# A change to a kernel

A Trainium2 kernel in raw Bass. Each change is traced through the code before it is run; then its result is given, and at the end why.

## The inputs

From the reference program:

~~~python
D_MODEL = 1024
BATCH = 1
SEQ = 256
DEPTH = 2
N_A_LAYERS = DEPTH // 2
N_B_LAYERS = DEPTH - N_A_LAYERS
D_FF = 2816
A_HEADS = 8
A_KEY_DIM = 128
A_VAL_DIM = D_MODEL // A_HEADS
A_FORGET_DIM = A_HEADS * A_KEY_DIM
A_VAL_WIDTH = A_HEADS * A_VAL_DIM
A_IN_WIDTH = 2 * A_FORGET_DIM + 2 * A_VAL_WIDTH
A_CHUNK = 64
B_WINDOWS = (128, 512, 2048)
B_DILATIONS = (1, 4, 16)
B_GROUPS = 3
B_HEADS = 16
B_HEAD_DIM = D_MODEL // B_HEADS
B_QKV_WIDTH = B_GROUPS * B_HEADS * B_HEAD_DIM
B_BLOCK = 128
NUM_BUCKETS = 32
MAX_DISTANCE = 2048
EPS = 1e-6
N_A_LAYERS_2 = DEPTH // 2
N_B_LAYERS_2 = DEPTH - N_A_LAYERS_2
HEAD_DIM = 64
SB_HEADS = D_MODEL // HEAD_DIM
SWA_Q_HEADS = D_MODEL // HEAD_DIM
SWA_KV_HEADS = 4
SWA_GROUP = SWA_Q_HEADS // SWA_KV_HEADS
WINDOW = 128
Q_BLOCK = 128
ROPE_THETA = 10000.0
RMS_EPS = 1e-6
FFN_RES_SCALE = 0.5
_drawn_inputs = setup_inputs
def setup_inputs(seed=0):
    out = dict(first_inputs(seed))
    for name, value in second_inputs(seed + 1).items():
        if name != "x":
            out[name + "_2"] = value
    return out
def setup_inputs(seed=0):
    import zlib
    import numpy as np
    out = dict(_drawn_inputs(seed))
    spreads = {}
    factors = {'k_gain': 3.381,
     'b_q_gain': 3.607,
     'ffn1_norm_2': 6.31,
     'mix_norm_2': 4.928,
     'ffn2_norm_2': 7.312,
     'kv_norm_2': 8.0,
     'swa_sinks_2': 166.074,
     'final_norm_2': 23.987}
    for name, (base, spread) in spreads.items():
        noise = np.random.default_rng([zlib.crc32(name.encode()), seed]).standard_normal(out[name].shape)
        drawn = base * np.exp(spread * noise) if base else spread * noise
        out[name] = __import__('jax').numpy.asarray(drawn.astype(out[name].dtype))
    for name, factor in factors.items():
        out[name] = (out[name] * factor).astype(out[name].dtype)
    return out
~~~

## The kernel

This version passes the check below. Parts that the changes do not touch are left out, as marked.

~~~python
import math
from contextlib import ExitStack
import numpy as np
import concourse.bass as bass
from concourse import mybir
ALU = mybir.AluOpType
ACT = mybir.ActivationFunctionType
AX = mybir.AxisListType
F32 = mybir.dt.float32
F32R = mybir.dt.float32r
I32 = mybir.dt.int32
P = 128
T = 256
D = 1024
KC = D // P
# ... lines 16 to 22 left out
GATE_MIN = 2.0 ** -60
GATE_MAX_IN = 60.0 * math.log(2.0)
NEG = -1e30
HEADS = 16
HD = 64
GROUPS = 3
# ... lines 29 to 34 left out
A_HEADS = 8
# ... lines 36 to 103 left out
def build_program(nc, io, upto=None):
# ... lines 105 to 176 left out
    ROW = 3 * P
# ... lines 178 to 180 left out
    bias_rows = sb("bias_rows", [P, GROUPS, ROW], F32, spare)
# ... lines 182 to 200 left out
    lb = sb("lb", [P, A_HEADS])
    oml = sb("oml", [P, A_HEADS])
    ln_oml = sb("ln_oml", [P, A_HEADS])
    lbt = sb("lbt", [P, 4, A_HEADS])
# ... lines 205 to 244 left out
    ps = ctx.enter_context(nc.psum_tensor("ps", [P, 8, 2 * T], F32))
# ... lines 246 to 268 left out
    lb_exp = sem("lb_exp")
    lb_ready = sem("lb_ready")
    eps_ready = sem("eps_ready")
    bias_in, bias_masked, bias_made, bias_copied, bias_stored = [sem(n) for n in ("bias_in", "bias_masked", "bias_made", "bias_copied", "bias_stored")]
# ... lines 273 to 331 left out
    before = dict(zip(order[1:], order))
# ... lines 333 to 372 left out
    HG_BIAS_BANK = 6
    HG_BIAS_AT = (8, 10, 12)
# ... lines 375 to 447 left out
    def dl_slot(t):
        return t // DL_UNIT, t % DL_UNIT, t % DL_UNIT >= 2 * GROUPS
# ... lines 450 to 514 left out
    sw_oT = [sb(f"sw_oT{n}", [P, KC, T], F32R, region) for n in range(2)]
# ... lines 516 to 520 left out
    SW_UNITS = HEADS // 4
# ... lines 522 to 538 left out
    def _(sp):
# ... lines 540 to 587 left out
        for layer in layers:
# ... lines 589 to 604 left out
            if layer == "swa":
                twos("swa", (io["swa_w_q_2"][0], 0))
                rows_of("swa_out", io["swa_w_o_2"][0])
# ... lines 608 to 612 left out
    def _(pe):
# ... lines 614 to 700 left out
        def out_slot(name, m, oT, o_base, mid):
# ... lines 702 to 730 left out
        def hgrn():
            st, e = stages["hgrn"], reads["hgrn"]
            def early(t):
                if t == 3:
                    pe.wait_ge(aux_ready, 1)
            def late(t):
# ... lines 737 to 783 left out
            for t in range(HG_TICKS):
# ... lines 785 to 787 left out
                elif t < HG_SLOTS:
                    products(n, n // 2, n % 2, "k8", xg_hi, xg_lo, st["fill"] + t, t % 2,
                             wait_x=(xg_ready, g_before[e]) if t == 0 else None, mid=lambda: early(t))
                else:
                    if t == HG_SLOTS:
                        pe.wait_ge(hg_oln, sum(start + 5 < HG_SLOTS for start in HG_START))
                        pe.wait_ge(bias_copied, GROUPS)
                    out_slot("hgrn_out", t - HG_SLOTS, hg_oT, 0, lambda: late(t))
# ... lines 796 to 803 left out
                late(t)
                if t in HG_BIAS_AT:
                    g = HG_BIAS_AT.index(t)
                    if g:
                        pe.wait_ge(bias_copied, g)
                    else:
                        pe.wait_ge(bias_masked, 2)
                    nc.tensor.matmul(ps[:, HG_BIAS_BANK, 0:ROW], rbx8[:, P * g:P * (g + 1)], onehot[:, ROW * g:ROW * (g + 1)],
                                     start=True, stop=True).then_inc(bias_made, 1)
        def dil():
            st, e, ek = stages["dil"], reads["dil"], reads["dil"] - 1
            def steps(point):
                slot = dl_projected(point)
                if slot is not None and not dl_slot(slot)[2]:
# ... lines 818 to 873 left out
            for t in range(DL_TICKS):
                if t < DL_SLOTS:
                    n = st["base"] + t
                    u, j, values = dl_slot(t)
                    hi, lo = operand["k" if values or j % 2 else "g"]
                    if values:
                        value_products(n, n // 2, n % 2, "k8", hi, lo, st["fill"] + t, t % 2, mid=lambda: steps(2 * t))
                    else:
                        products(n, n // 2, n % 2, "k8", hi, lo, st["fill"] + t, t % 2,
                                 wait_x=(xg_ready, g_before[e]) if t == 0 else None, mid=lambda: steps(2 * t))
                    if t == 0:
                        sum_squares(e)
                else:
                    if t == DL_SLOTS:
                        pe.wait_ge(dl_ln, 2 * GROUPS * DL_UNITS)
                    out_slot("dil_out", t - DL_SLOTS, dl_oT, 8, lambda: steps(2 * t))
                steps(2 * t + 1)
        def stick():
            st, e = stages["stick"], reads["stick"]
            def early(t):
                for u in sk_sums_at(t):
                    for part, done, last in ((sk_hi, sk_hid, False), (sk_lo, sk_lod, True)):
                        for odd in range(2):
                            pe.wait_ge(done, 2 * u + odd + 1)
                            nc.tensor.matmul(sk_second(sk_all, odd), sk_suffix[:, :], sk_second(part, odd),
                                             start=False, stop=last, skip_group_check=True)
                            nc.tensor.matmul(sk_first(sk_all, odd), sk_suffix[:, :], sk_first(part, odd),
                                             start=False, stop=False, skip_group_check=True)
                            mm = nc.tensor.matmul(sk_first(sk_all, odd)[:, :, P:T], sk_ones[:, :], sk_second(part, odd),
                                                  start=False, stop=last, skip_group_check=True)
                    mm.then_inc(sk_sum, 1)
            def late(t):
# ... lines 906 to 936 left out
            for t in range(SK_TICKS):
                n = st["base"] + t
                if SK_QK <= t < SK_SLOTS:
                    value_products(n, n // 2, n % 2, "k8", xg_hi, xg_lo, st["fill"] + t, t % 2, mid=lambda: early(t))
                elif t < SK_SLOTS:
                    products(n, n // 2, n % 2, "k8", xg_hi, xg_lo, st["fill"] + t, t % 2,
                             wait_x=(xg_ready, g_before[e]) if t == 0 else None, mid=lambda: early(t))
                else:
                    if t == SK_SLOTS:
                        pe.wait_ge(sk_wr, SK_UNITS)
                    out_slot("stick_out", t - SK_SLOTS, sk_oT, 16, lambda: early(t))
                if t == 0:
                    sum_squares(e)
                late(t)
# ... lines 951 to 965 left out
        def swa():
            st, e = stages["swa"], reads["swa"]
            def early(t):
                for u in sw_at(t, 1):
                    pe.wait_ge(evac_done, st["fill"] + u + 3)
                    if u:
                        pe.wait_ge(sw_sin, u)
                    if u > 2:
                        pe.wait_ge(o_ready, 24 + 2 * (u - 2))
                    nc.tensor.matmul(ps[:, SW_OUT, :], const("rot"), sw_t[:, u % 2, :], start=True, stop=True).then_inc(sw_rot, 1)
                for u in sw_at(t, 3):
                    pe.wait_ge(sw_sc0, u + 1)
                    pe.wait_ge(sw_sc1, u + 1)
                    if u + 1 < SW_UNITS:
                        pe.wait_ge(sw_masked, 8 * (u + 2))
                    for a in range(4):
                        for tile in range(2):
                            nc.tensor.transpose(sw_keys0(sw_turn, a)[:, P * tile:P * (tile + 1)], sw_biased(u, a, tile)[:, 0:P], ident)
                        tr = nc.tensor.transpose(sw_keys1(sw_turn, a), sw_biased(u, a, 1)[:, P:T], ident)
                    tr.then_inc(sw_turned, 1)
            def late(t):
                for u in sw_at(t, 3):
# ... lines 988 to 990 left out
                    pe.wait_ge(sw_sin, min(u + 3, SW_UNITS))
# ... lines 992 to 1018 left out
            for t in range(SW_TICKS):
                if t < SW_UNITS:
                    n = st["base"] + t
                    products(n, n // 2, n % 2, "k8", xg_hi, xg_lo, st["fill"] + t, t % 2,
# ... lines 1023 to 1031 stand in the diff
        pe.wait_ge(x_arrived, 16)
        for m in range(NPAIR):
            for c in range(2):
                for t in range(T // P):
                    tr = nc.tensor.transpose(ps[:, X_BANKS[m], T * c + P * t:T * c + P * (t + 1)],
# ... lines 1037 to 1072 left out
    def _(act):
# ... lines 1074 to 1078 left out
        def split_high(n, n2, par, kind, halves=(0, 1)):
# ... lines 1080 to 1082 left out
            for half in halves:
# ... lines 1084 to 1086 left out
                nc.scalar.activation(whi[:, par, off:off + size], raw[:, 2 * par + half, :size], ACT.Copy).then_inc(hi_done, 1)
        def high_x(e, m, fill):
            act.wait_ge(evac_done, fill + 3)
            for which, col in updates[e][1]:
                for c in range(2 * m, 2 * m + 2):
                    nc.scalar.activation(operand[which][0][:, c, :], x[:, c, :], ACT.Copy,
# ... lines 1093 to 1097 left out
            for c in range(2 * m, 2 * m + 2) if e == LAST else ():
                col = GAIN["final_norm_2"] + c
                nc.scalar.activation(fin[:, c, :], x[:, c, :], ACT.Copy, scale=gains[:, col:col + 1]).then_inc(final_y, 1)
# ... lines 1101 to 1108 left out
        def ffn(f):
            st = stages[f"up{f}"]
            def body(i):
# ... lines 1112 to 1116 left out
                nc.scalar.activation(pair(gate[:, :]), wide(UP_BANKS[0], 0), ACT.Copy).then_inc(gate_copied, 1)
# ... lines 1118 to 1129 left out
                nc.scalar.activation(pair(h[:, :]), wide(UP_BANKS[1], 0), ACT.Copy).then_inc(h_copied, 1)
                split_high(*ahead_of(st, i, 1), (1,))
                act.wait_ge(h_made, p + 1)
                nc.scalar.activation(hidden(i, 0), pair(h[:, :]), ACT.Copy).then_inc(hhi_done, 1)
# ... lines 1134 to 1142 left out
        def out_slot(name, m):
            st = stages[name]
            for pair_of in range(NPAIR) if m == NPAIR - 1 else ():
                high_x(update_of[name], pair_of, st["fill"] + pair_of)
            split_high(*ahead_of(st, m // 2, m % 2))
        def hgrn():
# ... lines 1149 to 1168 left out
            def late(t):
                for hd in hg_heads(t, 5):
                    act.wait_ge(hg_oss, hd + 1)
                    if hd:
                        act.wait_ge(hg_on, hd)
                    nc.scalar.activation(hg_rms[:, :], hg_sums(hd), ACT.Ln, scale=1.0 / P, bias=eps[:, :]).then_inc(hg_oln, 1)
                    act.wait_ge(hg_oln, hd + 1)
                    nc.scalar.activation(hg_rms[:, :], hg_rms[:, :], ACT.Exp, scale=-0.5).then_inc(hg_or, 1)
                for u in hg_split(t):
                    act.wait_ge(hg_og, u + 1)
                    nc.scalar.activation(hg_oT[0][:, 2 * u:2 * u + 2, :], hg_out[:, 2 * u:2 * u + 2, :], ACT.Copy).then_inc(hg_ohi, 1)
                for hd in hg_heads(t, 4):
                    act.wait_ge(hg_o, hd + 1)
                    if hd:
                        act.wait_ge(hg_oss, hd)
                    nc.scalar.activation(hg_osq[:, :], ps[:, HG_OUT, 0:T], ACT.Square).then_inc(hg_os2, 1)
                    nc.scalar.activation(hg_out[:, hd, :], ps[:, HG_OUT, 0:T], ACT.Copy).then_inc(hg_oc, 1)
            def store_bias(g, quarter):
                rows = REPEAT // 2
                act.dma_start(bass.AP(bias_dram.tensor, HEADS * P * ROW * g + rows * ROW * quarter, [[4 * rows * ROW, P], [ROW, rows], [1, ROW]]),
                              bias_rows[:, g:g + 1, :].broadcast_to([P, rows, ROW])).then_inc(bias_stored, 16)
            at_mask = CONST_AT["hg_mask"][0]
            act.dma_start(hg_mask[:, :, :].rearrange("p l t -> p (l t)"), io["consts"][:, at_mask:at_mask + (LEVELS - 1) * P]).then_inc(hg_mask_in, 16)
            for t in range(HG_TICKS):
                if t == 1:
                    act.wait_ge(lb_steps, 2)
                    nc.scalar.activation(lbt[:, 0:2, :], lbt[:, 0:2, :], ACT.Exp).then_inc(lb_exp, 1)
                for nth in range(BIAS_STORES):
                    if t == min(HG_BIAS + 2 + nth, HG_TICKS - 4 + nth // 3):
                        if nth % 4 == 0:
                            act.wait_ge(bias_copied, nth // 4 + 1)
                        store_bias(nth // 4, nth % 4)
                if t < HG_SLOTS:
                    u, j = hg_slot(t)
                    n = st["base"] + t
                    if t % 3 == 2 and t - 1 < HG_PAIRED:
                        decays(t - 1)
                    if t == 0:
                        split_high(*ahead_of(st, 0, 0), (0,))
# ... lines 1208 to 1213 stand in the diff
                    if j == 0:
                        sigmoid_exp(3 * u + 1, hg_exp[:, :], hg_exp[:, :], -1.0)
                        sigmoid_end(3 * u + 1, hg_exp[:, :])
                    if j == 1:
# ... lines 1218 to 1221 left out
                        if u == 0:
                            act.wait_ge(lb_ready, 7)
                            nc.scalar.activation(ln_oml[:, :], lbt[:, 3, :], ACT.Ln).then_inc(hg_ln, 1)
# ... lines 1225 to 1235 left out
                        for a in range(2):
                            hd, cols = 2 * u + a, slice(T * a, T * (a + 1))
                            lf = nc.scalar.activation(c[:, cols], c[:, cols], ACT.Ln, scale=oml[:, hd:hd + 1], bias=lb[:, hd:hd + 1])
# ... lines 1239 to 1241 left out
                    if j == 2:
# ... lines 1243 to 1247 left out
                        for tt in range(T // P):
                            op = nc.scalar.activation(hg_v[:, u % 2, tt, :], bank_of(st["fill"] + t)[:, W2 * tt:W2 * (tt + 1)], ACT.Copy,
                                                      scale=r_col[:, tt:tt + 1])
                        op.then_inc(evac_done, 1)
                    if j == 3:
                        sigmoid_exp(HG_QFI + u + 1, hg_gate(u), hg_gate(u), -1.0)
# ... lines 1254 to 1263 stand in the diff
        def dil():
            st = stages["dil"]
            def load_bias(hd):
                src = bass.AP(bias_dram.tensor, hd * P * ROW + P - 1, [[ROW - 1, P], [HEADS * P * ROW, GROUPS], [1, T]])
                act.dma_start(dl_bias[:, hd % 2, :, :], src).then_inc((dl_bias_in0, dl_bias_in1)[hd % 2], 16)
            def steps(point):
                slot = dl_projected(point)
                if slot is not None and not dl_slot(slot)[2]:
                    n = dl_qk_number(slot)
                    act.wait_ge(dl_ss, n + 1)
                    if n:
                        act.wait_ge(dl_qkd, n)
                    nc.scalar.activation(dl_rr[:, :], ps[:, BANK_SUM, :], ACT.Ln, scale=1.0 / HD, bias=eps[:, :]).then_inc(dl_ln, 1)
                    act.wait_ge(dl_ln, n + 1)
                    nc.scalar.activation(dl_rr[:, :], dl_rr[:, :], ACT.Exp, scale=-0.5).then_inc(dl_rrd, 1)
                for two in dl_due(point, DL_PV):
                    u, c = divmod(two, 2)
                    if c == 1:
                        act.wait_ge(dl_pv, two + 1)
                        nc.scalar.activation(flat(dl_oT[0][:, 2 * u:2 * u + 2, :]), ps[:, DL_OUT, :], ACT.Copy).then_inc(dl_ohi, 1)
                for hd in dl_due(point, DL_TURN):
                    act.wait_ge(dl_turned, hd + 1)
                    if hd > 1:
                        act.wait_ge(dl_pv, hd // 2)
                    nc.scalar.activation(dl_PT[:, hd % 2, :], dl_ps, ACT.Copy).then_inc(dl_PTd, 1)
                for hd in dl_due(point, DL_SCORES):
                    act.wait_ge(dl_neg, hd + 1)
                    S = dl_S[:, hd % 2, :]
                    for tile, keys in ((1, T), (0, P)):
                        ex = nc.scalar.activation(dl_blocks(S, keys), dl_blocks(S, keys), ACT.Exp, bias=dl_nmax[:, hd % 2, tile:tile + 1],
                                                  accum_out=dl_sum[:, hd % 2, tile:tile + 1])
                    ex.then_inc(dl_exp, 1)
                    if hd + 2 < HEADS:
                        load_bias(hd + 2)
# ... lines 1298 to 1308 left out
            for t in range(DL_TICKS):
                steps(2 * t)
                if t < DL_SLOTS:
                    n = st["base"] + t
                    split_high(n + 2, (n + 2) // 2, n % 2, kinds[n + 2], (0,))
# ... lines 1314 to 1325 stand in the diff
                for u in sk_sums_at(t):
                    act.wait_ge(sk_sum, u + 1)
                    nc.scalar.activation(sk_w[:, u, :], sk_all, ACT.Exp).then_inc(sk_wr, 1)
            def late(t):
                for u in sk_scores_at(t):
                    act.wait_ge(sk_z, u + 1)
                    nc.scalar.activation(sk_e[:, :], sk_all, ACT.Abs).then_inc(sk_abs, 1)
                    act.wait_ge(sk_abs, u + 1)
                    nc.scalar.activation(sk_e[:, :], sk_e[:, :], ACT.Exp, scale=-1.0).then_inc(sk_ex, 1)
                    act.wait_ge(sk_ex, u + 1)
                    for odd in range(2):
                        own = slice(3 * T * odd, 3 * T * (odd + 1))
                        nc.scalar.activation(sk_e[:, own], sk_e[:, own], ACT.Ln, bias=1.0).then_inc(sk_ln, 1)
                    if u:
                        act.wait_ge(sk_sum, u)
                    for odd in range(2):
                        own = slice(3 * T * odd, 3 * T * (odd + 1))
                        act.wait_ge(sk_spd, 2 * u + odd + 1)
                        nc.scalar.activation(sk_hi[:, own], sk_sp[:, own], ACT.Copy).then_inc(sk_hid, 1)
                for u in sk_values_at(t):
                    act.wait_ge(sk_pv, u + 1)
                    nc.scalar.activation(flat(sk_oT[0][:, 2 * u:2 * u + 2, :]), ps[:, SK_OUT, :], ACT.Copy).then_inc(sk_ohi, 1)
            for t in range(SK_TICKS):
                n = st["base"] + t
                early(t)
                if t < SK_SLOTS:
                    if t == 0:
                        split_high(*ahead_of(st, 0, 0), (0,))
                        stage_norm("stick")
                        for tile, name in ((sk_mask, "neg_mask"), (sk_ident, "ident"), (sk_suffix, "neg_suffix"), (sk_ones, "neg_ones")):
                            nc.scalar.activation(tile[:, :], const(name), ACT.Copy).then_inc(sk_const, 1)
                    split_high(n + 2, (n + 2) // 2, n % 2, kinds[n + 2], (0, 1) if t else (1,))
                else:
                    out_slot("stick_out", t - SK_SLOTS)
                late(t)
        def swa_kv():
# ... lines 1362 to 1372 left out
            nc.scalar.activation(flat(kdup[:, :, :]), ps[:, KV_DUP:KV_DUP + 2, :].rearrange("p b n -> p (b n)"), ACT.Copy).then_inc(kv_dupd, 1)
        def swa():
            st = stages["swa"]
            def early(t):
                for u in sw_at(t, 3):
                    act.wait_ge(sw_turned, u + 1)
                    if u:
                        act.wait_ge(sw_pv, u)
                    nc.scalar.activation(sw_PT[:, :], sw_turn, ACT.Copy).then_inc(sw_PTd, 1)
            def late(t):
                for u in sw_at(t, 3):
                    act.wait_ge(sw_pv, u + 1)
                    nc.scalar.activation(flat(sw_oT[0][:, 2 * u:2 * u + 2, :]), ps[:, SW_OUT, :], ACT.Copy).then_inc(sw_ohi, 1)
                for u in sw_at(t, 1):
                    act.wait_ge(sw_neg, u + 1)
                    for a in range(4):
                        for tile in range(2):
                            S = sw_biased(u, a, tile)
                            nc.scalar.activation(S, S, ACT.Exp, bias=sw_nmax[:, u % 2, tile, a:a + 1],
                                                 accum_out=sw_sum[:, u % 2, tile, a:a + 1]).then_inc(sw_exp, 1)
                    act.wait_ge(sw_dm, u + 1)
                    nc.scalar.activation(sw_sink[:, u % 2, :, :], sw_sink[:, u % 2, :, :], ACT.Exp).then_inc(sw_snk, 1)
            for t in range(SW_TICKS):
                early(t)
                if t < SW_UNITS:
                    if t == 0:
# ... lines 1399 to 1408 stand in the diff
        for half in range(2):
            split_high(*slot0(0), (half,))
            for m in range(2 * half, 2 * half + 2):
                high_x(0, m, m)
# ... lines 1413 to 1445 left out
        nc.scalar.activation(out_sb[:, 0, :], ps[:, OUT_TURNED[0]:OUT_TURNED[0] + 2, :].rearrange("p b n -> p (b n)"), ACT.Copy,
                             scale=r[:, LAST % 2, 0:1]).then_inc(final_copied[0], 1)
    @block.vector
    def _(dve):
# ... lines 1450 to 1459 left out
        def update_x(e, m, source, scale):
            if e == 0:
                op = nc.vector.tensor_copy(xpair(m), source)
            else:
                op = nc.vector.scalar_tensor_tensor(xpair(m), source, scale, xpair(m), ALU.mult, ALU.add)
            op.then_inc(evac_done, 1)
        def low_x(e, m):
            uses = updates[e][1]
            for n, (which, col) in enumerate(uses):
                ready = xg_ready if which == "g" else xk_ready
                for c in range(2):
                    dve.wait_ge(xhi_done, g_before[e] + k_before[e] + 2 * (len(uses) * m + n) + c + 1)
                    hi, lo = [o[:, 2 * m + c, :] for o in operand[which]]
                    nc.vector.scalar_tensor_tensor(lo, x[:, 2 * m + c, :], gains[:, col + 2 * m + c:col + 2 * m + c + 1],
                                                   hi.bitcast(F32), ALU.mult, ALU.subtract).then_inc(ready, 1)
        def norm(e, between=None, cols=T, bank=BANK_SUM):
            dve.wait_ge(ss_ready, e + 1)
            nc.vector.tensor_scalar(ms[:, 0:cols], ps[:, bank, 0:cols], 1.0 / D, EPS, ALU.mult, ALU.add).then_inc(ms_ready, 1)
# ... lines 1478 to 1480 left out
            nc.vector.scalar_tensor_tensor(newton[:, 0, 0:cols], r0[:, 0:cols], -0.5, r0[:, 0:cols], ALU.mult, ALU.mult).then_inc(newton_a, 1)
            dve.wait_ge(newton_a, e + 1)
            nc.vector.tensor_tensor(newton[:, 1, 0:cols], newton[:, 0, 0:cols], ms[:, 0:cols], ALU.mult).then_inc(newton_b, 1)
            dve.wait_ge(newton_b, e + 1)
            nc.vector.scalar_tensor_tensor(r[:, e % 2, 0:cols], newton[:, 1, 0:cols], 1.5, r0[:, 0:cols], ALU.add, ALU.mult).then_inc(r_ready, 1)
            dve.wait_ge(r_ready, e + 1)
        def stage_norm(name, between=None):
            if norms[name] != norms.get(before.get(name)):
                norm(norms[name], between)
            elif between:
                between()
        def scaled(out, fill, e, factor=None):
            if factor is None:
                op = nc.vector.tensor_tensor(pair(out), pair(bank_of(fill)), r_of(e), ALU.mult)
            else:
                op = nc.vector.scalar_tensor_tensor(pair(out), pair(bank_of(fill)), factor, r_of(e), ALU.mult, ALU.mult)
            op.then_inc(evac_done, 1)
        def norm_columns(nth, e):
            dve.wait_ge(r_ready, e + 1)
            for tt in range(T // P):
                if tt or nth:
                    dve.wait_ge(r_col_ready, T // P * nth + tt)
                nc.vector.tensor_tensor_reduce(r_diag[:, :], r[:, e % 2, P * tt:P * (tt + 1)], ident, 1.0, 0.0, ALU.mult, ALU.max,
                                               r_col[:, tt:tt + 1]).then_inc(r_col_ready, 1)
            dve.wait_ge(r_col_ready, T // P * (nth + 1))
        def scaled_values(out, fill):
            for tt in range(T // P):
                op = nc.vector.tensor_scalar(out[:, tt, :], bank_of(fill)[:, W2 * tt:W2 * (tt + 1)], r_col[:, tt:tt + 1], None, ALU.mult)
            op.then_inc(evac_done, 1)
        def ffn(f):
            st, e = stages[f"up{f}"], reads[f"up{f}"]
            def body(i):
# ... lines 1513 to 1516 left out
                nc.vector.tensor_tensor(pair(gate[:, :]), wide(UP_BANKS[0], 1), pair(gate[:, :]), ALU.add).then_inc(evac_done, 1)
# ... lines 1518 to 1521 left out
                nc.vector.tensor_tensor(pair(gate[:, :]), pair(gate[:, :]), r_of(e), ALU.mult).then_inc(gate_made, 1)
# ... lines 1523 to 1525 left out
                nc.vector.tensor_scalar(gate_e[:, :], gate_e[:, :], EXP_MAX, 1.0, ALU.min, ALU.add).then_inc(gate_den, 1)
                split_low(*ahead_of(st, i, 1), (0,))
                dve.wait_ge(h_copied, p + 1)
                nc.vector.tensor_tensor(pair(h[:, :]), wide(UP_BANKS[1], 1), pair(h[:, :]), ALU.add).then_inc(evac_done, 1)
                dve.wait_ge(gs_done, p + 1)
                dve.wait_ge(evac_done, st["fill"] + 2 * i + 4)
                nc.vector.tensor_tensor(h[:, :], h[:, :], gate_s[:, :], ALU.mult).then_inc(h_made, 1)
# ... lines 1533 to 1535 left out
            for m in range(NPAIR):
                split_low(*ahead_of(st, m, 0))
                dve.wait_ge(slot_done, at(st, m, 1)[0] + 3)
                nc.vector.scalar_tensor_tensor(pair(xpair(m)), wide(DOWN_BANKS[m % 2], 1), 0.5, pair(xpair(m)), ALU.mult, ALU.add).then_inc(half_added, 1)
                dve.wait_ge(half_added, NPAIR * f + m + 1)
                nc.vector.scalar_tensor_tensor(pair(xpair(m)), wide(DOWN_BANKS[m % 2], 0), 0.5, pair(xpair(m)), ALU.mult, ALU.add).then_inc(evac_done, 1)
# ... lines 1542 to 1544 left out
        def out_slot(name, m):
            st, e = stages[name], update_of[name]
            for pair_of in range(NPAIR) if m == NPAIR - 1 else ():
                if pair_of < NPAIR - 1:
                    dve.wait_ge(out_ready, out_before(name) + pair_of + 1)
                else:
                    dve.wait_ge(slot_done, st["base"] + m + 3)
                update_x(e, pair_of, ps[:, OUT_BANKS[name][pair_of], :], 1.0)
                if pair_of:
                    low_x(e, pair_of - 1)
            if m == NPAIR - 1:
                low_x(e, m)
            split_low(*ahead_of(st, m // 2, m % 2))
        def hgrn():
            st, e = stages["hgrn"], reads["hgrn"]
            def queries(t):
                for hd in hg_queries(t):
# ... lines 1562 to 1564 left out
                    for level in range(LEVELS):
                        op = nc.vector.tensor_tensor(hg_half(hg_E[:, hd % HG_DEEP, level, :], level, 1), hg_half(hg_E[:, hd % HG_DEEP, level, :], level, 1),
                                                     hg_half(q, level, 1), ALU.mult)
# ... lines 1568 to 1592 left out
            def late(t):
                if t != HG_GATE[-1]:
                    split_outputs(t)
                for hd in hg_heads(t, 5):
                    dve.wait_ge(hg_or, hd + 1)
                    nc.vector.scalar_tensor_tensor(hg_out[:, hd, :], hg_out[:, hd, :], aux[:, HG_NORM:HG_NORM + 1], hg_rms[:, :],
                                                   ALU.mult, ALU.mult).then_inc(hg_on, 1)
                if t == HG_GATE[-1]:
                    split_outputs(t)
            nc.vector.memset(rbx[BUCKETS:BUCKETS + 1, :], NEG).then_inc(bias_masked, 1)
            dve.wait_ge(bias_in, 32)
            dve.wait_ge(bias_masked, 1)
            nc.vector.tensor_copy(rbx8[:, :].rearrange("p (n k) -> p n k", k=REPEAT), rbx[:, :].unsqueeze(2).broadcast_to([BUCKETS + 1, GROUPS * HEADS, REPEAT])).then_inc(bias_masked, 1)
            stage_norm("hgrn", lambda: split_low(*ahead_of(st, 0, 0), (0,)))
            norm_columns(0, e)
            for t in range(HG_TICKS):
# ... lines 1609 to 1626 stand in the diff
                        if t:
                            dve.wait_ge(evac_done, st["fill"] + t + 2)
                        if j == 0 and u:
                            dve.wait_ge(hg_qs, u)
                        if j == 1 and u:
                            dve.wait_ge(hg_e, 3 * u)
                        if j == 3:
                            dve.wait_ge((hg_qs, hg_e, hg_gs)[min(u, 2)], (HG_UNITS, HG_QFI, u - 1)[min(u, 2)])
                        scaled(raw_in, st["fill"] + t, e)
                        dve.wait_ge(evac_done, st["fill"] + t + 3)
                        if j == 1:
# ... lines 1638 to 1643 stand in the diff
                        if u == 0:
                            dve.wait_ge(hg_kept, 2)
                        for a in range(2):
                            cols = slice(T * a, T * (a + 1))
                            op = nc.vector.tensor_tensor_scan(c[:, cols], hg_keep[:, :], c[:, cols], 0.0, ALU.mult, ALU.add)
                        op.then_inc(hg_cum, 1)
                        dve.wait_ge(hg_s, 3 * u + 3)
                        dve.wait_ge(hg_cum, u + 1)
                        for a in range(2):
                            hd, cols = 2 * u + a, slice(T * a, T * (a + 1))
                            nc.vector.scalar_tensor_tensor(ck[:, cols], ck[:, cols], ln_oml[:, hd:hd + 1], c[:, cols],
                                                           ALU.subtract, ALU.add).then_inc(hg_ckd, 1)
                        if u:
                            split_low(n + 1, (n + 1) // 2, (n + 1) % 2, kinds[n + 1], (1,))
                    if t % 3 == 2 or t == HG_SLOTS - 1:
                        copies(t)
                    queries(t)
                    split_low(n + 2, (n + 2) // 2, n % 2, kinds[n + 2], (1,) if t == 0 else (0,) if j == 1 and u else (0, 1))
                    if t % 3 != 2 and t < HG_SLOTS - 1:
                        copies(t)
                    if t == 0:
# ... lines 1665 to 1669 left out
                        nc.vector.tensor_tensor(lbt[:, 2, :], l0, l1, ALU.max).then_inc(lb_ready, 1)
                        dve.wait_ge(lb_ready, 1)
                        nc.vector.tensor_tensor(lbt[:, 0, :], l0, lbt[:, 2, :], ALU.subtract).then_inc(lb_steps, 1)
                        nc.vector.tensor_tensor(lbt[:, 1, :], l1, lbt[:, 2, :], ALU.subtract).then_inc(lb_steps, 1)
                    late(t)
                else:
                    queries(t)
                    copies(t)
                    late(t)
                    out_slot("hgrn_out", t - HG_SLOTS)
        def dil():
            st, e, ek = stages["dil"], reads["dil"], reads["dil"] - 1
            def steps(point):
                slot = dl_projected(point)
                if slot is not None and not dl_slot(slot)[2]:
                    n, (u, j, _) = dl_qk_number(slot), dl_slot(slot)
                    g = j // 2
                    dve.wait_ge(dl_rrd, n + 1)
                    if j % 2 == 0:
                        if u:
                            dve.wait_ge(dl_scored, 4 * u)
                        op = nc.vector.scalar_tensor_tensor(dl_q[:, g, :], dl_t[:, slot % 2, :], q_gain[:, g:g + 1],
                                                            dl_rr[:, :], ALU.mult, ALU.mult)
                    else:
                        if u > 1:
                            dve.wait_ge(dl_scored, 4 * (u - 1))
                        op = nc.vector.scalar_tensor_tensor(dl_k[:, u % 2, g, :], dl_t[:, slot % 2, :], aux[:, HG_NORM + 1 + g:HG_NORM + 2 + g],
                                                            dl_rr[:, :], ALU.mult, ALU.mult)
# ... lines 1698 to 1704 left out
                for hd in dl_due(point, DL_SCALE):
                    dve.wait_ge(dl_exp, hd + 1)
                    nc.vector.reciprocal(dl_rcp[:, hd % 2, :], dl_sum[:, hd % 2, :]).then_inc(dl_rd, 1)
                    dve.wait_ge(dl_rd, hd + 1)
                    own = dl_S[:, hd % 2, 0:GROUPS * T]
                    nc.vector.tensor_scalar(own, own, dl_rcp[:, hd % 2, 1:2], None, ALU.mult).then_inc(dl_sc1, 1)
                for hd in dl_due(point, DL_SCORES):
# ... lines 1712 to 1716 left out
                    for tile, keys in ((1, T), (0, P)):
                        nc.vector.tensor_tensor_reduce(dl_blocks(S, keys), dl_scores(hd, keys), dl_bias[:, hd % 2, :, T - keys:T],
                                                       1.0, -3.0e38, ALU.add, ALU.max, dl_max[:, hd % 2, tile:tile + 1]).then_inc(dl_biased, 1)
                    dve.wait_ge(dl_biased, 2 * hd + 2)
                    nc.vector.tensor_scalar(dl_nmax[:, hd % 2, :], dl_max[:, hd % 2, :], -1.0, None, ALU.mult).then_inc(dl_neg, 1)
            nc.vector.tensor_scalar(q_gain[:, :], aux[:, HG_NORM + 1 + GROUPS:HG_NORM + 1 + 2 * GROUPS], HD ** -0.5, None, ALU.mult).then_inc(q_gain_ready, 1)
# ... lines 1723 to 1725 left out
            for t in range(DL_TICKS):
                steps(2 * t)
                if t < DL_SLOTS:
                    n = st["base"] + t
                    u, j, values = dl_slot(t)
                    dve.wait_ge(slot_done, n + 3)
                    if values:
# ... lines 1733 to 1735 left out
                        if j == 2 * GROUPS:
                            steps(2 * t + 1)
                    else:
                        earlier = [s for s in range(t) if s % 2 == t % 2 and not dl_slot(s)[2]]
# ... lines 1740 to 1750 left out
                else:
                    out_slot("dil_out", t - DL_SLOTS)
                if t >= DL_SLOTS or dl_slot(t)[1] != 2 * GROUPS:
                    steps(2 * t + 1)
        def stick():
            st, e = stages["stick"], reads["stick"]
            def late(t):
                for u in sk_scores_at(t):
                    for odd in range(2):
                        own = slice(3 * T * odd, 3 * T * (odd + 1))
                        dve.wait_ge(sk_ln, 2 * u + odd + 1)
                        nc.vector.scalar_tensor_tensor(sk_sp[:, own], sk_all[:, own], 0.0, sk_e[:, own], ALU.max, ALU.add).then_inc(sk_spd, 1)
                    if u:
                        dve.wait_ge(sk_sum, u)
                    for odd in range(2):
                        own = slice(3 * T * odd, 3 * T * (odd + 1))
                        dve.wait_ge(sk_hid, 2 * u + odd + 1)
                        nc.vector.tensor_tensor(sk_lo[:, own], sk_sp[:, own], sk_hi[:, own].bitcast(F32), ALU.subtract).then_inc(sk_lod, 1)
                for u in sk_values_at(t):
                    dve.wait_ge(sk_ohi, u + 1)
                    nc.vector.tensor_tensor(flat(sk_oT[1][:, 2 * u:2 * u + 2, :]), ps[:, SK_OUT, :],
                                            flat(sk_oT[0][:, 2 * u:2 * u + 2, :]).bitcast(F32), ALU.subtract).then_inc(o_ready, 2)
            stage_norm("stick", lambda: split_low(*ahead_of(st, 0, 0), (0,)))
            norm_columns(2, e)
            for t in range(SK_TICKS):
                n = st["base"] + t
                if t >= SK_SLOTS:
                    out_slot("stick_out", t - SK_SLOTS)
                    late(t)
# ... lines 1780 to 1795 left out
                late(t)
        def swa_kv():
# ... lines 1798 to 1810 left out
            nc.vector.tensor_tensor(pair(kv_s[:, :]), pair(ps[:, KV_ROT, :]), rope_of(1), ALU.mult).then_inc(kv_sin, 1)
            dve.wait_ge(kv_cos, 1)
            dve.wait_ge(kv_sin, 1)
            nc.vector.tensor_tensor(kv_c[:, :], kv_c[:, :], kv_s[:, :], ALU.add).then_inc(kv_sum, 1)
            split_low(*ahead_of(st, 0, 1))
        def swa():
            st, e = stages["swa"], reads["swa"]
            def early(t):
                for u in sw_at(t, 1):
                    dve.wait_ge(sw_rot, u + 1)
                    if u:
                        dve.wait_ge(sw_qr, u)
                    nc.vector.tensor_tensor(pair(sw_s[:, :]), pair(ps[:, SW_OUT, :]), rope_of(1), ALU.mult).then_inc(sw_sin, 1)
                    dve.wait_ge(sw_cos, u + 1)
                    dve.wait_ge(sw_sin, u + 1)
                    if u > 1:
                        dve.wait_ge(sw_scored, u - 1)
                    nc.vector.tensor_tensor(sw_q[:, u % 2, :], sw_c[:, u % 2, :], sw_s[:, :], ALU.add).then_inc(sw_qr, 1)
            def late(t):
                for u in sw_at(t, 3):
                    dve.wait_ge(sw_ohi, u + 1)
                    nc.vector.tensor_tensor(flat(sw_oT[1][:, 2 * u:2 * u + 2, :]), ps[:, SW_OUT, :],
                                            flat(sw_oT[0][:, 2 * u:2 * u + 2, :]).bitcast(F32), ALU.subtract).then_inc(o_ready, 2)
                for u in sw_at(t, 1):
                    dve.wait_ge(sw_scored, u + 1)
                    if u > 1:
                        dve.wait_ge(sw_turned, u - 1)
                    for a in range(4):
                        for tile in range(2):
                            keys = T if tile else P
                            nc.vector.tensor_tensor_reduce(sw_biased(u, a, tile), sw_scores(a, tile), swa_mask[:, T - keys:T], 1.0,
                                                           sinks[:, 4 * u + a:4 * u + a + 1], ALU.add, ALU.max,
                                                           sw_max[:, u % 2, tile, a:a + 1]).then_inc(sw_masked, 1)
                    dve.wait_ge(sw_masked, 8 * u + 8)
                    nc.vector.tensor_scalar(sw_nmax[:, u % 2, :, :], sw_max[:, u % 2, :, :], -1.0, None, ALU.mult).then_inc(sw_neg, 1)
                    dve.wait_ge(sw_neg, u + 1)
                    nc.vector.tensor_tensor(sw_sink[:, u % 2, :, :], sw_nmax[:, u % 2, :, :],
                                            sinks[:, 4 * u:4 * u + 4].unsqueeze(1).broadcast_to([P, 2, 4]), ALU.add).then_inc(sw_dm, 1)
            def last(t):
                for u in sw_at(t, 2):
                    dve.wait_ge(sw_snk, u + 1)
                    dve.wait_ge(sw_exp, 8 * u + 8)
                    nc.vector.tensor_tensor(sw_den[:, u % 2, :, :], sw_sum[:, u % 2, :, :], sw_sink[:, u % 2, :, :], ALU.add).then_inc(sw_dn, 1)
                    dve.wait_ge(sw_dn, u + 1)
                    nc.vector.reciprocal(sw_rcp[:, u % 2, :, :], sw_den[:, u % 2, :, :]).then_inc(sw_rd, 1)
                    dve.wait_ge(sw_rd, u + 1)
                    own = sw_S[:, u % 2, 0:4 * T].rearrange("p (a k) -> p a k", a=4)
                    nc.vector.tensor_tensor(own, own, sw_rcp[:, u % 2, 1, :].unsqueeze(2).broadcast_to([P, 4, T]), ALU.mult).then_inc(sw_sc1, 1)
            stage_norm("swa", lambda: split_low(*ahead_of(st, 0, 0), (0,)))
            for t in range(SW_TICKS):
                early(t)
                last(t)
                if t < SW_UNITS:
# ... lines 1864 to 1868 left out
                late(t)
                if t < SW_UNITS:
                    split_low(*ahead_of(st, t // 2, t % 2), (0, 1) if t else (1,))
                else:
                    out_slot("swa_out", t - SW_UNITS)
# ... lines 1874 to 1905 left out
        for half in range(2):
            nc.vector.tensor_scalar(out_sb[:, 1, D // 2 * half:D // 2 * (half + 1)], ps[:, OUT_TURNED[2 + half], :], r[:, LAST % 2, 1:2], None,
                                    ALU.mult).then_inc(final_copied[1], 1)
    @block.gpsimd
    def _(pool):
        pool.sem_inc(gr_done, 1)
        pool.sem_inc(hT_ready, 1)
        def add_squares(e, m):
            pool.wait_ge(acc_done, NPAIR * e + m)
            pool.wait_ge(sq_done, (NPAIR - 1) * e + m)
            nc.gpsimd.tensor_tensor(acc[:, :], acc[:, :], squares_of[m][:, :], ALU.add).then_inc(acc_done, 1)
        def ffn(f):
            st, e = stages[f"up{f}"], reads[f"up{f}"]
            pool.wait_ge(r_ready, e + 1)
            with pool.Fori(0, FPAIRS) as i:
                p = FPAIRS * f + i
                pool.wait_ge(gate_made, p + 1)
                nc.gpsimd.tensor_tensor(pair(gate_r[:, :]), pair(gate[:, :]), r_of(e), ALU.mult).then_inc(gr_done, 1)
                pool.wait_ge(gr_done, p + 2)
                pool.wait_ge(sig_ready, p + 1)
                nc.gpsimd.tensor_tensor(gate_s[:, :], gate_r[:, :], gate_s[:, :], ALU.mult).then_inc(gs_done, 1)
# ... lines 1927 to 1933 left out
        def hgrn():
# ... lines 1935 to 1938 left out
            for t in range(HG_TICKS):
                for u in range(HG_UNITS):
                    if t == HG_QFI + u + 1:
# ... lines 1942 to 1944 left out
                        nc.gpsimd.tensor_tensor(hg_g[:, :], hg_raw[u % 2][:, :], hg_gate(u), ALU.mult).then_inc(hg_gs, 1)
                if t % 3 == 2 and t < HG_QFI:
# ... lines 1947 to 1950 left out
                    nc.gpsimd.tensor_tensor(hg_q[:, u % 2, :], hg_raw[0][:, :], hg_exp[:, :], ALU.mult).then_inc(hg_qs, 1)
# ... lines 1952 to 1964 left out
                for u in hg_units(t, 0):
# ... lines 1966 to 1968 left out
                    nc.gpsimd.tensor_tensor(out, out, hg_g[:, :], ALU.mult).then_inc(hg_og, 1)
            out_stage("hgrn_out")
        def dil():
            st = stages["dil"]
            for point in range(2 * DL_TICKS):
                for hd in dl_due(point, DL_SCALE):
                    pool.wait_ge(dl_rd, hd + 1)
                    own = dl_S[:, hd % 2, GROUPS * T:]
                    nc.gpsimd.tensor_tensor(own, own, dl_rcp[:, hd % 2, 0:1].broadcast_to([P, GROUPS * P]), ALU.mult).then_inc(dl_sc0, 1)
# ... lines 1978 to 1980 left out
        def swa_kv():
# ... lines 1982 to 1984 left out
            nc.gpsimd.tensor_tensor(pair(kv_c[:, :]), pair(kv_t[:, :]), rope_of(0), ALU.mult).then_inc(kv_cos, 1)
        def swa():
            st = stages["swa"]
            for u in range(SW_UNITS + 1):
                if u < SW_UNITS:
# ... lines 1990 to 1992 left out
                    nc.gpsimd.tensor_tensor(pair(sw_c[:, u % 2, :]), pair(sw_t[:, u % 2, :]), rope_of(0), ALU.mult).then_inc(sw_cos, 1)
                if u:
                    pool.wait_ge(sw_rd, u)
                    own = sw_S[:, (u - 1) % 2, 4 * T:6 * T].rearrange("p (a k) -> p a k", a=4)
                    nc.gpsimd.tensor_tensor(own, own, sw_rcp[:, (u - 1) % 2, 0, :].unsqueeze(2).broadcast_to([P, 4, P]), ALU.mult).then_inc(sw_sc0, 1)
            out_stage("swa_out")
# ... lines 1999 to 2039 left out
~~~

## The check

Each version is built for the chip and then run in the instruction-level simulator with its race detector on. The run must end, and the outputs must be finite and agree with the reference within bounds. A version can fail by a data race, a semaphore race, a deadlock, NaN or inf, wrong values, a read of memory that it has not written, or a refusal by the build. The simulator fills memory that was never written with NaN and refuses most reads of bytes that still belong to an earlier tile. The race detector takes semaphore waits and drains, with what follows from them, as order. Queue order serves between TensorE's matmuls and transposes, except in the row-tile case below; on another engine it does not order a compute instruction's write after an earlier compute instruction's read, whatever the distance. It also counts as data races, when nothing orders them, two engines on one PSUM bank and 32-partition quadrant, reads included; two matmuls from different row tiles of one tiling mode into one bank and quadrant; and two Pool instructions in which different Q7 cores both read or both write the same 16 partitions, the cores being counted from each operand's start partition. A wait on an engine's compute instruction covers its earlier compute instructions. Most reads of SBUF or PSUM bytes last written under another tensor's name are refused, padding included.

## Change 1, to the kernel above

~~~diff
--- before.py
+++ after.py
@@ -1023,9 +1023,13 @@
                              wait_x=(xg_ready, g_before[e]) if t == 0 else None, mid=lambda: early(t))
                     if t == 0:
                         sum_squares(e)
+                elif t < SW_UNITS + 2:
+                    out_slot("swa_out", t - SW_UNITS, sw_oT, 24, lambda: early(t))
                 else:
-                    out_slot("swa_out", t - SW_UNITS, sw_oT, 24, lambda: early(t))
-                late(t)
+                    early(t)
+                    out_slot("swa_out", t - SW_UNITS, sw_oT, 24, lambda: late(t))
+                if t < SW_UNITS + 2:
+                    late(t)
         pe.wait_ge(const_in, 16)
         pe.wait_ge(rows_arrived, 16)
         nc.tensor.transpose(ps[:, BANK_SUM, 0:FIRST_ROWS], rows_in[0:FIRST_ROWS, :], ident[0:FIRST_ROWS, 0:FIRST_ROWS]).then_inc(rows_turned, 1)
@@ -1208,6 +1212,10 @@
                         stage_norm("hgrn")
                     else:
                         split_high(n + 2, (n + 2) // 2, n % 2, kinds[n + 2], (0,))
+                    if t - 1 in HG_BIAS_AT:
+                        g = HG_BIAS_AT.index(t - 1)
+                        act.wait_ge(bias_made, g + 1)
+                        nc.scalar.activation(bias_rows[:, g, :], ps[:, HG_BIAS_BANK, 0:ROW], ACT.Copy).then_inc(bias_copied, 1)
                     if j != 1 or u == 0:
                         split_high(n + 2, (n + 2) // 2, n % 2, kinds[n + 2], (1,))
                     late(t)
@@ -1254,10 +1262,6 @@
                         sigmoid_end(HG_QFI + u + 1, hg_gate(u))
                     if t % 3 == 0:
                         decays(t)
-                    if t - 1 in HG_BIAS_AT:
-                        g = HG_BIAS_AT.index(t - 1)
-                        act.wait_ge(bias_made, g + 1)
-                        nc.scalar.activation(bias_rows[:, g, :], ps[:, HG_BIAS_BANK, 0:ROW], ACT.Copy).then_inc(bias_copied, 1)
                 else:
                     late(t)
                     out_slot("hgrn_out", t - HG_SLOTS)
@@ -1314,12 +1318,17 @@
                     if t == 0:
                         stage_norm("dil")
                         nc.scalar.activation(dl_blk[:, :], const("blk64"), ACT.Copy).then_inc(dl_blkr, 1)
+                    turn_first = dl_slot(t)[1] > 2 * GROUPS
                     if not dl_slot(t)[2]:
                         squared(t)
+                    if turn_first:
+                        steps(2 * t + 1)
                     split_high(n + 2, (n + 2) // 2, n % 2, kinds[n + 2], (1,))
+                    if not turn_first:
+                        steps(2 * t + 1)
                 else:
                     out_slot("dil_out", t - DL_SLOTS)
-                steps(2 * t + 1)
+                    steps(2 * t + 1)
         def stick():
             st = stages["stick"]
             def early(t):
@@ -1399,10 +1408,10 @@
                         split_high(*ahead_of(st, 0, 0), (0,))
                         stage_norm("swa")
                     split_high(*ahead_of(st, t // 2, t % 2), (0, 1) if t else (1,))
-                elif t < SW_UNITS + 2:
+                elif t < SW_UNITS + 1:
                     out_slot("swa_out", t - SW_UNITS)
                 late(t)
-                if t >= SW_UNITS + 2:
+                if t >= SW_UNITS + 1:
                     out_slot("swa_out", t - SW_UNITS)
         act.wait_ge(gains_ready, 1)
         act.wait_ge(eps_ready, 1)
@@ -1609,18 +1618,6 @@
                 if t < HG_SLOTS:
                     u, j = hg_slot(t)
                     n = st["base"] + t
-                    if t == 1:
-                        dve.wait_ge(lb_exp, 1)
-                        nc.vector.tensor_tensor(lbt[:, 2, :], lbt[:, 0, :], lbt[:, 1, :], ALU.add).then_inc(lb_ready, 1)
-                        dve.wait_ge(lb_ready, 2)
-                        nc.vector.reciprocal(lbt[:, 3, :], lbt[:, 2, :]).then_inc(lb_ready, 1)
-                        dve.wait_ge(lb_ready, 3)
-                        nc.vector.tensor_tensor(lbt[:, 2, :], lbt[:, 0, :], lbt[:, 3, :], ALU.mult).then_inc(lb_ready, 1)
-                        nc.vector.tensor_tensor(oml[:, :], lbt[:, 1, :], lbt[:, 3, :], ALU.mult).then_inc(lb_ready, 1)
-                        dve.wait_ge(lb_ready, 5)
-                        nc.vector.tensor_scalar(lb[:, :], lbt[:, 2, :], GATE_MIN, None, ALU.max).then_inc(lb_ready, 1)
-                        nc.vector.tensor_scalar(lbt[:, 3, :], oml[:, :], GATE_MIN, None, ALU.max).then_inc(lb_ready, 1)
-                        dve.wait_ge(lb_ready, 7)
                     if j != 2:
                         raw_in = hg_raw[(0, 1, None, u % 2)[j]][:, :]
                         dve.wait_ge(slot_done, n + 3)
@@ -1638,6 +1635,18 @@
                             nc.vector.tensor_scalar(raw_in, raw_in, GATE_MAX_IN, -GATE_MAX_IN, ALU.min, ALU.max).then_inc(hg_d, 2)
                         else:
                             nc.vector.tensor_scalar(hg_exp[:, :] if j == 0 else hg_gate(u), raw_in, -GATE_MAX_IN, None, ALU.max).then_inc(hg_d, 1)
+                    if t == 1:
+                        dve.wait_ge(lb_exp, 1)
+                        nc.vector.tensor_tensor(lbt[:, 2, :], lbt[:, 0, :], lbt[:, 1, :], ALU.add).then_inc(lb_ready, 1)
+                        dve.wait_ge(lb_ready, 2)
+                        nc.vector.reciprocal(lbt[:, 3, :], lbt[:, 2, :]).then_inc(lb_ready, 1)
+                        dve.wait_ge(lb_ready, 3)
+                        nc.vector.tensor_tensor(lbt[:, 2, :], lbt[:, 0, :], lbt[:, 3, :], ALU.mult).then_inc(lb_ready, 1)
+                        nc.vector.tensor_tensor(oml[:, :], lbt[:, 1, :], lbt[:, 3, :], ALU.mult).then_inc(lb_ready, 1)
+                        dve.wait_ge(lb_ready, 5)
+                        nc.vector.tensor_scalar(lb[:, :], lbt[:, 2, :], GATE_MIN, None, ALU.max).then_inc(lb_ready, 1)
+                        nc.vector.tensor_scalar(lbt[:, 3, :], oml[:, :], GATE_MIN, None, ALU.max).then_inc(lb_ready, 1)
+                        dve.wait_ge(lb_ready, 7)
                     else:
                         c, ck = hg_c[:, u % 2, :], hg_ck[:, u % 2, :]
                         dve.wait_ge(hg_lf, u + 1)
~~~

### Trace

Step 1, the hunks in order.
- Hunk 1, TensorE `swa`: for `t >= SW_UNITS + 2`, `early(t)` runs before `out_slot` and `late(t)` becomes its `mid`. It touches SW_OUT, `sw_turn`, `sw_oT`, `sw_turned` and `sw_pv`.
- Hunks 2 and 3, ScalarE `hgrn`: the copy of `ps[:, HG_BIAS_BANK, 0:ROW]` into `bias_rows[:, g, :]` moves up, between the two halves of `split_high`. It touches bank 6, `bias_made` and `bias_copied`.
- Hunk 4, ScalarE `dil`: `steps(2 * t + 1)` moves before the second `split_high` when `dl_slot(t)[1] > 6`.
- Hunk 5, ScalarE `swa`: at `t == SW_UNITS + 1`, `late(t)` now precedes `out_slot`.
- Hunks 6 and 7, VectorE `hgrn`: the `if t == 1:` block over `lbt`, `oml`, `lb` and `lb_ready` moves from above `if j != 2:` to just above `else:`.

Step 2, hunk 1. SW_UNITS is 16 // 4 = 4. For t = 0..3 the products branch is as before, and the new tail `if t < SW_UNITS + 2: late(t)` still calls `late`. For t = 4 and 5, `out_slot(..., lambda: early(t))` and then `late(t)` are as before. For t = 6 and up, early, out_slot with late inside, and no second `late`. Each helper therefore runs once per t. Is `late` inside `out_slot` early enough for the output to need it, or late enough to wait on something behind it? The body of `out_slot` (lines 702 to 730) and most of `late` are left out. `sw_at(t, 3)` is also not printed. What is visible is that `late` waits on ScalarE and VectorE semaphores, whose producers depend on `sw_turned` from `early(t)`, and `early(t)` now goes out before the slot. No cycle shows in the printed lines.

Step 3, hunks 2 and 3. HG_BIAS_AT is (8, 10, 12), so the copies come at t = 9, 11 and 13. TensorE issues the matmul for g at tick 8, 10 or 12, after `late(t)`, waiting for `bias_copied` >= g (g = 1, 2) or `bias_masked` >= 2. ScalarE at t = 9 waits `bias_made` >= 1, which tick 8 of TensorE gives. Does the new place run at every one of those ticks? It stands after the `if t == 0 / else` split inside `if t < HG_SLOTS`, as the old place did. TensorE's tick 8 could need a later ScalarE item only if that item lay between the old and new places in tick 9. Those items are the half-1 split of operand n + 2, which tick 11 consumes. The consumer `store_bias(nth // 4, ...)` still waits `bias_copied` >= nth // 4 + 1 by semaphore. The copy reads PSUM on ScalarE, which is legal, with a 1536-byte row inside a 2 KiB bank. Nothing breaks here.

Step 4, hunk 4. `steps(2 * t + 1)` occurs once in each path: under `turn_first`, under `not turn_first`, or in the `else` for t >= DL_SLOTS. The half-1 split of n + 2 is delayed behind waits such as `dl_turned` and `dl_pv`. TensorE issues those at the same point or earlier, and needs the split only for slot n + 2. Several of the bodies are omitted, but no backward wait is visible.

Step 5, hunk 5. At t = 5 ScalarE now runs `late(5)` before `out_slot("swa_out", 1)`. `late` may wait `sw_pv` >= u + 1 for u in `sw_at(5, 3)`. TensorE's `late(5)` follows its slot 5, whose weight splits were issued by ScalarE in earlier ticks, since `ahead_of` runs ahead. How far `ahead_of` reaches is left out, so that much stays open. The printed lines show no certain failure.

Step 6, hunks 6 and 7, where indentation decides. Before the change the lines read: `if j != 2:` with its raw_in work (its inner `if j == 1: ... else:` one level deeper), then `else:` with `c, ck = hg_c[:, u % 2, :], ...`. The `else:` paired with `if j != 2:`. After the change `if t == 1:` stands at the same column between them:
`if j != 2: ...`
`if t == 1: ... dve.wait_ge(lb_ready, 7)`
`else: c, ck = ...; dve.wait_ge(hg_lf, u + 1)`.
Python pairs the `else:` with the nearest `if` of that column, `if t == 1:`. So the scan block is now emitted at every t except 1 and no longer only at j == 2. The syntax is valid and all names are bound, so tracing the program raises no error from this.

Step 7, VectorE at t = 0. Whatever `hg_slot(0)` gives, t is not 1, so the else body is emitted. Its first instruction is `dve.wait_ge(hg_lf, u + 1)`, asking at least 1. Who raises `hg_lf`? ScalarE does, with the `lf` activations `nc.scalar.activation(c[:, cols], c[:, cols], ACT.Ln, scale=oml[...], bias=lb[...])`; the line carrying the increment falls in the omitted 1239 to 1241. Ahead of them for u == 0 ScalarE executes `act.wait_ge(lb_ready, 7)`. The lowest unit comes first, so the first `hg_lf` lies behind that wait.

Step 8, who brings `lb_ready` to 7. At t == 0 VectorE issues one increment, `tensor_tensor(lbt[:, 2, :], l0, l1, ALU.max).then_inc(lb_ready, 1)`, later in the same tick than the else body. The six others (add, reciprocal, two mults, two maxes) are in the t == 1 block. All seven sit behind the blocked wait on VectorE's own queue. ScalarE also halts at t == 1 on `act.wait_ge(lb_steps, 2)`, because both `lb_steps` increments come in VectorE's t == 0 block after the wait. `lb_exp` then never rises.

Step 9, could some other increment free it? The same block also waits `hg_s` >= 3u + 3 and `hg_cum`, but those come after `hg_lf`. The gate logarithm needs `lb` and `oml`, written only by VectorE at t == 1, so an earlier `hg_lf` would mean reading unwritten bytes. The cycle is VectorE on `hg_lf`, ScalarE on `lb_steps` and then `lb_ready`, and VectorE again. Its waits do not depend on timing. TensorE stalls in turn, because the low splits stop.

Step 10, weighing. The hgrn stage's first VectorE tick holds the certain fault. The changes in `dil` and `swa` are not known to be reached afterwards. Had it passed that wait, repeated scans over `hg_c` would spoil values, but that comes later. The forecast is a hang at hgrn t = 0.

Verdict before the run: it deadlocks (chance of passing: 2 in 100).

### Result

The version deadlocked.

~~~text
DeadlockException: Deadlock detected!
simulate(): machine quiescent with 53 timeline(s) still parked — deadlock:
  core 0 I-11441: parked on SemWait { wait: SyncWait { sync_type: semaphore, id: 119, ant_name: Some("lb_steps"), wait_mode: sem_ge_imm, wait_value: Some(2), wait_reg: None }, receive_overhead_ns: 8 }
  core 0 I-14307: parked on SemWait { wait: SyncWait { sync_type: semaphore, id: 171, ant_name: Some("hg_lf"), wait_mode: sem_ge_imm, wait_value: Some(1), wait_reg: None }, receive_overhead_ns: 11 }
  core 0 I-17099: parked on SemWait { wait: SyncWait { sync_type: semaphore, id: 173, ant_name: Some("hg_ckd"), wait_mode: sem_ge_imm, wait_value: Some(1), wait_reg: None }, receive_overhead_ns: 35 }
[cut]
~~~

## Trying a fix

Steps 6 to 8 found it: I-14307 is VectorE's `hg_lf` >= 1, I-11441 ScalarE's `lb_steps` >= 2. I-17099 awaits `hg_ckd` >= 1, raised later in that scan body; the list is cut. A repair must restore the scan's `j == 2` condition.

~~~diff
--- before.py
+++ after.py
@@ -1648,5 +1648,5 @@
                         nc.vector.tensor_scalar(lbt[:, 3, :], oml[:, :], GATE_MIN, None, ALU.max).then_inc(lb_ready, 1)
                         dve.wait_ge(lb_ready, 7)
-                    else:
+                    if j == 2:
                         c, ck = hg_c[:, u % 2, :], hg_ck[:, u % 2, :]
                         dve.wait_ge(hg_lf, u + 1)
~~~

`if j == 2:` is the exact complement of `if j != 2:`, so VectorE reaches both `lb_steps` increments at t = 0, and the moved block stays after the raw work at t = 1. Increment counts and space return to the old ones. The risk is a second hang hidden behind this one: ScalarE's reordered `steps` in `dil`, before the split, rests on left-out lines. The earlier bias copy and the `swa` order look sound, so passing is more likely. Chance of passing: 77 in 100.

The patched version passed the check.

The run confirms that the condition was the fault and that no second one stops the check; it was not run on a chip. The patch cures the pairing and gives up no overlap and no part of the change, since the moved block keeps its new place. That VectorE skips the scan at t = 0 rests on the left-out `hg_slot`. The `dil` and `swa` hunks passed together, not each alone.

## Why change 1 failed

The deciding rule is Python's pairing of an `else:` with the nearest `if` of its column, together with the in-order waits in the code. Before the change the block `if t == 1:` stood above `if j != 2:`, so nothing came between that `if` and its `else:`. On a chip the same waits could not be met, since the ScalarE and VectorE queues are strict FIFO by the Trainium skill's "PSUM — Partial Sum Buffer" page.

The trace in hindsight. The trace's forecast of a hang was right, and step 6 decided it by re-pairing the `else:`; steps 7 to 9 followed it to the cycle. Step 6 says too much with "at every t except 1": the block stands under `if t < HG_SLOTS:`, so the ticks from HG_SLOTS on do not emit it.

Step 2 is wrong where it calls it visible that `late` waits on semaphores "whose producers depend on `sw_turned`". The one wait printed in TensorE's `late` is on `sw_sin`, which VectorE raises after waiting for `sw_rot`.

Step 3 is incomplete where it says "Those items are" the half-1 split: `late(t)`, the sigmoid work under `if j == 0` and, since 9 % 3 is 0, `decays(t)` also stand between the new and the old place of the copy at tick 9. The patched version keeps that move, so the gap did no harm in the check.

Step 7 placed the `hg_lf` increment in left-out lines. Steps 2, 4 and 5 rested on left-out bodies such as `late`, `out_slot` and `ahead_of`. The patched version keeps those hunks, which settles their doubts for the check.

To carry over. When a block that begins with `if` is moved in code that emits a kernel, check whether an `else:` or `elif` at the same column follows the new place, and which `if` it now belongs to; then run the first trip's waits by hand.
